# A change to a kernel

A Trainium2 kernel in Tile for eight cores. Each change is traced through the code before it is run; then its result is given, and at the end why.

## The inputs

From the reference program:

~~~python
D_MODEL = 1024
BATCH = 1
SEQ = 512
DEPTH = 1
A_HEADS = 8
A_HEAD_DIM = 64
A_WIDTH = A_HEADS * A_HEAD_DIM
MOBA_BLOCK = 256
MOBA_TOPK = 3
MOBA_QCHUNK = 32
ROPE_THETA = 10000.0
B_HEADS = 4
B_HEAD_DIM = 128
B_WIDTH = B_HEADS * B_HEAD_DIM
MLSTM_CHUNK = 64
CONV_WIDTH = 4
D_FF = ((8 * D_MODEL + 3 * 256 - 1) // (3 * 256)) * 256
NORM_EPS = 1e-6
IN_SIZES = [A_WIDTH, A_WIDTH, A_WIDTH,
            2 * B_WIDTH,
            B_WIDTH, B_WIDTH,
            B_HEADS, B_HEADS,
            D_MODEL, D_MODEL]
IN_WIDTH = sum(IN_SIZES)
IN_SPLITS = [int(s) for s in np.cumsum(IN_SIZES)[:-1]]
kernel_name = "moba_mlstm_gated_hybrid"
_drawn_inputs = setup_float32
def setup_float32(seed: int = 0) -> dict:
    key = jax.random.key(0)
    ks = jax.random.split(key, 16)
    nrm = jax.random.normal
    f32 = jnp.float32
    return {
        "x": nrm(ks[0], (BATCH, SEQ, D_MODEL), f32),
        "norm_mix_g": 1.0 + 0.02 * nrm(ks[1], (DEPTH, D_MODEL), f32),
        "w_in": nrm(ks[2], (DEPTH, D_MODEL, IN_WIDTH), f32) * D_MODEL ** -0.5,
        "conv_w": nrm(ks[3], (DEPTH, CONV_WIDTH, 2 * B_WIDTH), f32) * CONV_WIDTH ** -0.5,
        "b_igate": 0.1 * nrm(ks[4], (DEPTH, B_HEADS), f32),
        "b_fgate": jnp.linspace(3.0, 6.0, B_HEADS, dtype=f32)[None, :] + 0.1 * nrm(ks[5], (DEPTH, B_HEADS), f32),
        "mlstm_norm_g": 1.0 + 0.02 * nrm(ks[6], (DEPTH, B_WIDTH), f32),
        "w_proj_a": nrm(ks[7], (DEPTH, A_WIDTH, D_MODEL), f32) * A_WIDTH ** -0.5,
        "w_proj_b": nrm(ks[8], (DEPTH, B_WIDTH, D_MODEL), f32) * B_WIDTH ** -0.5,
        "w_out": nrm(ks[9], (DEPTH, D_MODEL, D_MODEL), f32) * D_MODEL ** -0.5,
        "norm_ffn_g": 1.0 + 0.02 * nrm(ks[10], (DEPTH, D_MODEL), f32),
        "w_gate_up": nrm(ks[11], (DEPTH, D_MODEL, 2 * D_FF), f32) * D_MODEL ** -0.5,
        "w_down": nrm(ks[12], (DEPTH, D_FF, D_MODEL), f32) * D_FF ** -0.5,
        "norm_final_g": 1.0 + 0.02 * nrm(ks[13], (D_MODEL,), f32),
    }
def setup_float32(seed=0):
    import zlib
    import numpy as np
    out = dict(_drawn_inputs(seed))
    spreads = {}
    factors = {'norm_mix_g': 4.548,
     'b_igate': 64.0,
     'mlstm_norm_g': 21.373,
     'norm_ffn_g': 4.1,
     'norm_final_g': 7.515}
    for name, (base, spread) in spreads.items():
        noise = np.random.default_rng([zlib.crc32(name.encode()), seed]).standard_normal(out[name].shape)
        drawn = base * np.exp(spread * noise) if base else spread * noise
        out[name] = __import__('jax').numpy.asarray(drawn.astype(out[name].dtype))
    for name, factor in factors.items():
        out[name] = (out[name] * factor).astype(out[name].dtype)
    return out
def setup_inputs():
    return {k: jnp.asarray(v).astype(jnp.bfloat16) for k, v in setup_float32(0).items()}
~~~

## The kernel

This version passes the check below. Lines that stand in the diff are not repeated here, as marked.

~~~python
import ml_dtypes
import numpy as np
import concourse.bass as bass
from concourse import mybir
F32 = mybir.dt.float32
BF = mybir.dt.bfloat16
ACT = mybir.ActivationFunctionType
ALU = mybir.AluOpType
AX = mybir.AxisListType
EPS = 1e-6
GROUPS = [list(range(8))]
def input_shard_spec():
    r8 = ("core_a", "core_b", "hbm")
    r4 = ("core_a", "core_b")
    return {
        "b_igate": (None, r4),
        "b_fgate": (None, r4),
        "mlstm_norm_g": (None, r8),
        "w_down": (None, r8, None),
    }
def _tables():
    r = np.arange(128)
    half = 32
    inv = 10000.0 ** (-np.arange(half, dtype=np.float64) / half)
# ... lines 25 to 42 stand in the diff
    V, S, G, PE = nc.vector, nc.scalar, nc.gpsimd, nc.tensor
    tab_bf, tab_f = _tables()
    cbf_d = nc.inline_tensor(tab_bf, name="tab_bf")
    cf_d = nc.inline_tensor(tab_f, name="tab_f")
    ENG = mybir.EngineType
    with tc.sbuf_pool(name="sb", bufs=1) as sb, tc.sbuf_pool(name="tmp", bufs=5) as tmp, \
            tc.psum_pool(name="ps", bufs=8) as pp, \
            tc.manual_schedule(engines={ENG.PE, ENG.DVE, ENG.Activation, ENG.Pool, ENG.SP}):
        def tf(name, shape=(128, 512)):
            return tmp.tile(list(shape), F32, name=name, tag="f")
        def tl(name, shape, dt=BF):
            return sb.tile(shape, dt, name=name)
        def ps(name, shape=(128, 512), dt=F32):
            return pp.tile(list(shape), dt, name=name, tag="p")
        Ya = tl("Ya", [64, 8, 64])
        Yb = tl("Yb", [64, 8, 66])
        Gt = tl("Gt", [128, 8, 2, 64])
# ... lines 60 to 83 stand in the diff
        w1 = tl("w1", [128, 8, 194])
        wqk = tl("wqk", [128, 8, 128])
        wqb = tl("wqb", [128, 8, 128])
# ... lines 87 to 115 stand in the diff
        wb = tl("wb", [128, 4, 1024])
        wo = tl("wo", [128, 8, 1024])
        Wa = ins["w_proj_a"][0].rearrange("(k p) c -> p k c", p=128)
# ... lines 119 to 124 stand in the diff
            for j in range(4):
                ld(xo[h * 64 + j * 16:h * 64 + (j + 1) * 16],
# ... lines 127 to 140 stand in the diff
        WG = ins["w_gate_up"][0].rearrange("(k p) c -> p k c", p=128)
        ld(wg[:], WG[:, :, bass.ds(pid * 352, 352)])
# ... lines 143 to 165 stand in the diff
            sems=13,
        ) as cc:
            s_ya, s_yb, s_g, s_ua, s_ub = cc.sems[:5]
            s_r, s_o = cc.sems[5:9], cc.sems[9:13]
            def a2a_rows(dst, src, sem):
                n = cc.remote_dma_broadcast_einops(dst, src, remote_sem=sem,
# ... lines 172 to 229 stand in the diff
            V.scalar_tensor_tensor(nab[:], xf[:], -1.0, xf[:], op0=ALU.mult, op1=ALU.min)
            ef = tl("ef", [128, 4], F32)
# ... lines 232 to 285 stand in the diff
            for j in range(4):
# ... lines 287 to 331 stand in the diff
                n = 512 - 128 * j
                mp = ps("mp")
                PE.matmul(mp[:, 0:n], kb[:, j * 128:(j + 1) * 128], qb[:, 128 * j:], start=True, stop=True)
# ... lines 335 to 340 stand in the diff
                          start=True, stop=True)
            fm = tl("fm", [128, 4], F32)
            V.tensor_tensor(fm[:], Mcp[:, 0:4], Fs[:], ALU.add)
            V.tensor_scalar(fm[:], fm[:], -85.0, None, op0=ALU.max)
            flo = tl("flo", [128, 4], F32)
            S.activation(flo[:], fm[:], ACT.Exp, scale=-1.0)
# ... lines 347 to 355 stand in the diff
                V.tensor_tensor(zg[:], z[:], rb[:], ALU.mult)
                tg = tf(f"tg{i}")
                S.activation(tg[:], zg[:], ACT.Tanh, scale=0.5)
# ... lines 359 to 389 stand in the diff
                    PE.transpose(t[:, f], src(f), idb[0:64, 0:64])
# ... lines 391 to 400 stand in the diff
                        cc_ = 4 * hf + c
# ... lines 402 to 414 stand in the diff
            G.tensor_tensor(rsb_[:], sqb[:], mhalf[0:64], ALU.pow)
            ybn = tl("ybn", [64, 4, 2, 64])
# ... lines 417 to 442 stand in the diff
                          start=True, stop=True)
            gf = tl("gf", [128, 8], F32)
            G.tensor_copy(gf[:], gf16[:])
            us = [tl(f"u2{h}", [128, 4, 64]) for h in range(2)]
            for h in range(2):
                V.tensor_tensor(us[h][:], up[:, :, h],
                                gf[:, 4 * h:4 * h + 4].unsqueeze(2).to_broadcast([128, 4, 64]), ALU.mult)
                s = (s_ua, s_ub)[h]
                n = cc.remote_dma_broadcast_einops(Uf[h][:], us[h][:].rearrange("c k t -> c (k t)"), remote_sem=s,
# ... lines 452 to 458 stand in the diff
                    for q in range(4):
                        nc.sync.dma_start(
                            out=h1r[h * 64 + q * 16:h * 64 + (q + 1) * 16, j],
                            in_=h1[h * 64 + j * 16:h * 64 + (j + 1) * 16, q * 128:(q + 1) * 128])
            sizes = [128, 128, 96]
            gu = []
            for c in range(3):
                for w in (wg, wu):
                    gu.append((w, c, ps("gu")))
            for h in range(2):
                for w, c, z in gu:
                    for k in range(4):
                        PE.matmul(z[0:sizes[c]], w[:, 4 * h + k, c * 128:c * 128 + sizes[c]],
                                  Uf[h][:, :, k * 64:(k + 1) * 64], start=(h == 0 and k == 0),
                                  stop=(h == 1 and k == 3))
            hT = []
            for c in range(3):
                n = sizes[c]
                sg = tf(f"sg{c}")
                S.activation(sg[0:n], gu[2 * c][2][0:n], ACT.Silu)
                a = tl(f"hT{c}", [128, 4, 8, 16])
                V.tensor_tensor(a[0:n].rearrange("c j s p -> c s j p"),
# ... lines 481 to 506 stand in the diff
                                                   remote_sem=s_o[j], repeat="R (q p) n -> S (R p) q n",
# ... lines 508 to 520 stand in the diff
~~~

## The check

Each version is built for the chip and then run in the instruction-level simulator with its race detector on. The run must end, and the outputs must be finite and agree with the reference within bounds. A version can fail by a data race, a semaphore race, a deadlock, NaN or inf, wrong values, a read of memory that it has not written, or a refusal by the build. The simulator fills memory that was never written with NaN and refuses most reads of bytes that still belong to an earlier tile. Tile gives a tile its slot at its first write; tiles of one tag take their slots in the order in which the code first writes them, while other ready work may be reordered; a deadlock over slots is found when the kernel is built.

## Change 1, to the kernel above

~~~diff
--- before.py
+++ after.py
@@ -25,18 +25,12 @@
     ang = np.arange(512, dtype=np.float64)[None, :] * inv[r % 32][:, None]
     cos = np.cos(ang)
     sin = np.sin(ang) * np.where((r % 64) < 32, 1.0, -1.0)[:, None]
-    ident = np.eye(128)
-    mask = np.where(r[None, :] > r[:, None], -1e30, 0.0)
-    sel = np.zeros((128, 4, 64))
-    m = np.arange(64)
-    for i in range(2):
-        sel[i * 64 + m, i, m] = 1.0
-        sel[i * 64 + (m + 32) % 64, 2 + i, m] = 1.0
-    bf = np.concatenate([ident, mask, sel.reshape(128, 256), cos, sin], axis=1)
-    tri = (r[:, None] <= r[None, :]).astype(np.float32)
+    swap = np.zeros((128, 128))
+    swap[(r // 64) * 64 + (r + 32) % 64, r] = 1.0
+    bf = np.concatenate([swap, cos, sin], axis=1)
     both = (r[:, None] % 64 == r[None, :] % 64).astype(np.float32)
     both16 = (r[:, None] % 16 == r[None, :] % 16).astype(np.float32)
-    f = np.concatenate([ident, tri, np.ones((128, 128)), both, both16], axis=1)
+    f = np.concatenate([both, both16], axis=1)
     return bf.astype(ml_dtypes.bfloat16), f.astype(np.float32)
 def kernel(tc, ins, outs):
     nc = tc.nc
@@ -60,24 +54,15 @@
         Uf = [tl("Ufa", [128, 8, 256]), tl("Ufb", [128, 8, 256])]
         Acc = [tl(f"Acc{j}", [128, 8, 128]) for j in range(4)]
         OutT = [tl(f"OutT{j}", [128, 1024]) for j in range(4)]
-        S.preload_act_table_set("natural_log_exp_and_others")
         x_sb = tl("x_sb", [128, 4, 1024])
         xv = ins["x"][0].rearrange("(j p) c -> p j c", p=128)
-        cbf = tl("cbf", [128, 1536])
-        cf = tl("cf", [128, 512], F32)
+        for q in range(4):
+            nc.scalar.dma_start(out=x_sb[:, :, q * 256:(q + 1) * 256], in_=xv[:, :, q * 256:(q + 1) * 256])
+        S.preload_act_table_set("natural_log_exp_and_others")
         gm16 = tl("gm16", [128, 8])
-        idb = tl("idb", [128, 128])
-        G.memset(idb[:], 1.0)
-        G.affine_select(out=idb[:], in_=idb[:], pattern=[[-1, 128]], compare_op=ALU.is_equal,
-                        fill=0.0, base=0, channel_multiplier=1)
-        for j in range(4):
-            nc.scalar.dma_start(out=x_sb[:, j], in_=xv[:, j])
-            if j == 0:
-                nc.scalar.dma_start(out=gm16[:], in_=ins["norm_mix_g"][0].rearrange("(k p) -> p k", p=128))
-        ident, mask = idb[:], cbf[:, 128:256]
-        sel = cbf[:, 256:512].rearrange("p (a m) -> p a m", a=4)
-        cosT, sinT = cbf[:, 512:1024], cbf[:, 1024:1536]
-        identf, trif, onesf, bothf = (cf[:, i * 128:(i + 1) * 128] for i in range(4))
+        def ld(dst, src):
+            nc.sync.dma_start(out=dst, in_=src)
+        ld(gm16[:], ins["norm_mix_g"][0].rearrange("(k p) -> p k", p=128))
         pid = nc.sync.partition_id()
         hd = pid // 2
         W = ins["w_in"][0].rearrange("(k p) c -> p k c", p=128)
@@ -87,29 +72,22 @@
         wkb = tl("wkb", [128, 8, 128])
         wga = tl("wga", [128, 8, 128])
         wgb = tl("wgb", [128, 8, 128])
-        def ld(dst, src):
-            nc.sync.dma_start(out=dst, in_=src)
-        ld(wqk[:, :, 0:64], W[:, :, bass.ds(pid * 64, 64)])
-        ld(wqk[:, :, 64:128], W[:, :, bass.ds(pid * 64 + 512, 64)])
-        ld(cf[:], cf_d[:, 0:512])
-        ld(w1[:, :, 192:193], W[:, :, bass.ds(hd + 3584, 1)])
-        ld(w1[:, :, 193:194], W[:, :, bass.ds(hd + 3588, 1)])
         ld(w1[:, :, 0:64], W[:, :, bass.ds(pid * 64 + 1024, 64)])
         ld(w1[:, :, 64:128], W[:, :, bass.ds(pid * 64 + 2560, 64)])
         ld(w1[:, :, 128:192], W[:, :, bass.ds(pid * 64 + 3072, 64)])
-        ld(cbf[:, 512:1536], cbf_d[:, 512:1536])
-        ld(cbf[:, 0:512], cbf_d[:, 0:512])
+        ld(w1[:, :, 192:193], W[:, :, bass.ds(hd + 3584, 1)])
+        ld(w1[:, :, 193:194], W[:, :, bass.ds(hd + 3588, 1)])
         ld(wqb[:], W[:, :, bass.ds(hd * 128 + 1536, 128)])
+        ld(wkb[:], W[:, :, bass.ds(hd * 128 + 2048, 128)])
         cw16 = tl("cw16", [128, 2, 4])
         CW = ins["conv_w"][0].rearrange("w c -> c w")
         ld(cw16[:, 0], CW[bass.ds(hd * 128, 128)])
         ld(cw16[:, 1], CW[bass.ds(hd * 128 + 512, 128)])
-        ld(wkb[:], W[:, :, bass.ds(hd * 128 + 2048, 128)])
-        bif16 = tl("bif16", [128, 2])
-        gml16 = tl("gml16", [128, 64])
-        nc.gpsimd.dma_start(out=bif16[:, 0:1], in_=ins["b_igate"][0].partition_broadcast(128))
-        nc.gpsimd.dma_start(out=bif16[:, 1:2], in_=ins["b_fgate"][0].partition_broadcast(128))
-        nc.gpsimd.dma_start(out=gml16[:], in_=ins["mlstm_norm_g"][0].partition_broadcast(128))
+        ld(wqk[:, :, 0:64], W[:, :, bass.ds(pid * 64, 64)])
+        ld(wqk[:, :, 64:128], W[:, :, bass.ds(pid * 64 + 512, 64)])
+        cbf = tl("cbf", [128, 1152])
+        ld(cbf[:], cbf_d[:])
+        swap, cosT, sinT = cbf[:, 0:128], cbf[:, 128:640], cbf[:, 640:1152]
         ld(wga[:], W[:, :, bass.ds(pid * 128 + 3592, 128)])
         ld(wgb[:], W[:, :, bass.ds(pid * 128 + 4616, 128)])
         wa = tl("wa", [128, 4, 1024])
@@ -119,6 +97,8 @@
         Wb = ins["w_proj_b"][0].rearrange("(k p) c -> p k c", p=128)
         Wo = ins["w_out"][0].rearrange("(k p) c -> p k c", p=128)
         for k in range(0, 4, 2):
+            ld(wb[:, k:k + 2], Wb[:, k:k + 2])
+        for k in range(0, 4, 2):
             ld(wa[:, k:k + 2], Wa[:, k:k + 2])
         xo = tl("xo", [128, 512])
         for h in range(2):
@@ -127,14 +107,6 @@
                    ins["x"][0][bass.ds(pid * 16 + j * 128, 16), h * 512:(h + 1) * 512])
         for k in range(0, 8, 2):
             ld(wo[:, k:k + 2], Wo[:, k:k + 2])
-        for k in range(0, 4, 2):
-            ld(wb[:, k:k + 2], Wb[:, k:k + 2])
-        gf16 = tl("gf16", [128, 8])
-        ld(gf16[:], ins["norm_ffn_g"][0].rearrange("(k p) -> p k", p=128))
-        gl16 = tl("gl16", [128, 128])
-        for q in range(8):
-            nc.sync.dma_start(out=gl16[q * 16:(q + 1) * 16],
-                              in_=ins["norm_final_g"][q * 128:(q + 1) * 128].partition_broadcast(16))
         wg = tl("wg", [128, 8, 352])
         wu = tl("wu", [128, 8, 352])
         wd = tl("wd", [128, 3, 1024])
@@ -143,23 +115,56 @@
         ld(wu[:], WG[:, :, bass.ds(pid * 352 + 2816, 352)])
         ld(wd[:, 0:2], ins["w_down"][0][0:256].rearrange("(k p) c -> p k c", p=128))
         ld(wd[0:96, 2], ins["w_down"][0][256:352])
+        idb = tl("idb", [128, 128])
+        G.memset(idb[:], 1.0)
+        G.affine_select(out=idb[:], in_=idb[:], pattern=[[-1, 128]], compare_op=ALU.is_equal,
+                        fill=0.0, base=0, channel_multiplier=1)
+        ident = idb[:]
+        wrm = tl("wrm", [128, 512])
+        V.memset(wrm[:], 0.0)
         zer = tl("zer", [128, 512], F32)
-        G.memset(zer[:], 0.0)
+        V.memset(zer[:], 0.0)
+        onesf = tl("onesf", [128, 128], F32)
+        V.memset(onesf[:], 1.0)
+        zps = [tl(f"zp{i}", [128, 515]) for i in range(2)]
+        for z in zps:
+            V.memset(z[:, 0:3], 0.0)
+        vab = tl("vab", [128, 4, 2, 65])
+        V.memset(vab[:], 1.0)
+        bif16 = tl("bif16", [128, 2])
+        gml16 = tl("gml16", [128, 64])
+        nc.gpsimd.dma_start(out=bif16[:, 0:1], in_=ins["b_igate"][0].partition_broadcast(128))
+        nc.gpsimd.dma_start(out=bif16[:, 1:2], in_=ins["b_fgate"][0].partition_broadcast(128))
+        nc.gpsimd.dma_start(out=gml16[:], in_=ins["mlstm_norm_g"][0].partition_broadcast(128))
+        epsc = tl("epsc", [128, 1], F32)
+        G.memset(epsc[:], EPS)
         mhalf = tl("mhalf", [128, 4], F32)
         G.memset(mhalf[:], -0.5)
-        epsc = tl("epsc", [128, 1], F32)
-        G.memset(epsc[:], EPS)
-        vab = tl("vab", [128, 4, 130])
-        G.memset(vab[:], 1.0)
-        zps = [tl(f"zp{i}", [128, 515]) for i in range(2)]
-        for z in zps:
-            G.memset(z[:, 0:3], 0.0)
+        identf = tl("identf", [128, 128], F32)
+        G.tensor_copy(identf[:], idb[:])
+        trif = tl("trif", [128, 128], F32)
+        G.memset(trif[:], 1.0)
+        G.affine_select(out=trif[:], in_=trif[:], pattern=[[1, 128]], compare_op=ALU.is_ge,
+                        fill=0.0, base=0, channel_multiplier=-1)
+        mask = tl("mask", [128, 128])
+        G.memset(mask[:], 0.0)
+        G.affine_select(out=mask[:], in_=mask[:], pattern=[[-1, 128]], compare_op=ALU.is_ge,
+                        fill=-1e30, base=0, channel_multiplier=1)
         bif = tl("bif", [128, 2], F32)
         G.tensor_copy(bif[:], bif16[:])
         gml = tl("gml", [128, 64], F32)
         G.tensor_scalar(gml[:], gml16[:], 0.5, None, op0=ALU.mult)
         gm = tl("gm", [128, 8], F32)
         V.tensor_copy(gm[:], gm16[:])
+        gf16 = tl("gf16", [128, 8])
+        gl16 = tl("gl16", [128, 128])
+        cf = tl("cf", [128, 256], F32)
+        bothf, cf16 = cf[:, 0:128], cf[:, 128:256]
+        G.dma_start(out=gf16[:], in_=ins["norm_ffn_g"][0].rearrange("(k p) -> p k", p=128))
+        G.dma_start(out=cf[:], in_=cf_d[:])
+        for q in range(8):
+            G.dma_start(out=gl16[q * 16:(q + 1) * 16],
+                        in_=ins["norm_final_g"][q * 128:(q + 1) * 128].partition_broadcast(16))
         with tc.collective(
             replica_groups=GROUPS,
             shared_outs=[Ya[:], Yb[:], Gt[:], Uf[0][:], Uf[1][:]] + [a[:] for a in Acc] + [o[:] for o in OutT],
@@ -172,58 +177,55 @@
                                                    rearrange="R (S p) j f -> S (j p) R f",
                                                    sizes=dict(S=8, p=16))
                 cc.wait_inc(sem, n, acquire=[dst])
+            wm = ps("wm")
+            for _ in range(6):
+                PE.matmul(wm[:], ident, wrm[:], start=True, stop=True)
             uT = tl("uT", [128, 8, 512])
-            ssq = tl("ssq", [128, 4], F32)
-            junk = tl("junk", [128, 1024])
-            for j in range(4):
-                tp = ps("tp", (128, 8, 128), BF)
-                for k in range(8):
-                    PE.transpose(tp[:, k], x_sb[:, j, k * 128:(k + 1) * 128], ident)
-                for q in range(2):
-                    V.tensor_tensor(
-                        uT[:, 4 * q:4 * q + 4, j * 128:(j + 1) * 128], tp[:, 4 * q:4 * q + 4],
-                        gm[:, 4 * q:4 * q + 4].unsqueeze(2).to_broadcast([128, 4, 128]), ALU.mult)
-                S.activation(junk[:], x_sb[:, j], ACT.Square, accum_out=ssq[:, j:j + 1])
+            ssq = tl("ssq", [128, 2, 4], F32)
+            junk = tl("junk", [128, 512])
+            for q in range(4):
+                tp = ps("tp", (128, 2, 512), BF)
+                for i in range(2):
+                    k = 2 * q + i
+                    for j in range(4):
+                        PE.transpose(tp[:, i, j * 128:(j + 1) * 128], x_sb[:, j, k * 128:(k + 1) * 128], ident)
+                    V.tensor_scalar(uT[:, k], tp[:, i], gm[:, k:k + 1], None, op0=ALU.mult)
+                if q % 2:
+                    for j in range(4):
+                        S.activation(junk[:], x_sb[:, j, (q // 2) * 512:(q // 2 + 1) * 512], ACT.Square,
+                                     accum_out=ssq[:, q // 2, j:j + 1])
+            sst = tl("sst", [128, 4], F32)
+            G.tensor_tensor(sst[:], ssq[:, 0], ssq[:, 1], ALU.add)
             lnx = tl("lnx", [128, 4], F32)
             rs = tl("rs", [128, 4], F32)
-            S.activation(lnx[:], ssq[:], ACT.Ln, scale=1.0 / 1024, bias=epsc[:])
+            S.activation(lnx[:], sst[:], ACT.Ln, scale=1.0 / 1024, bias=epsc[:])
             S.activation(rs[:], lnx[:], ACT.Exp, scale=-0.5)
+            rs8 = tl("rs8", [128, 4], F32)
+            G.tensor_scalar(rs8[:], rs[:], 0.125, None, op0=ALU.mult)
+            rsh = tl("rsh", [128, 4], F32)
+            G.tensor_scalar(rsh[:], rs[:], 0.5, None, op0=ALU.mult)
+            dg = tl("dg", [128, 8, 128])
+            G.tensor_tensor(dg[:], ident.unsqueeze(1).to_broadcast([128, 8, 128]),
+                            cw16[:].rearrange("p a b -> p (a b)").unsqueeze(2).to_broadcast([128, 8, 128]), ALU.mult)
             def proj(w):
                 z = ps("z")
                 for k in range(8):
                     PE.matmul(z[:], w[:, k], uT[:, k], start=(k == 0), stop=(k == 7))
                 return z
-            zqk = proj(wqk)
-            rbp = ps("rbp")
-            for j in range(4):
-                PE.matmul(rbp[:, j * 128:(j + 1) * 128], rs[:, j:j + 1].to_broadcast([128, 128]), identf,
-                          start=True, stop=True)
-            rb = tl("rb", [128, 512], F32)
-            S.copy(rb[:], rbp[:])
-            cosr = tl("cosr", [128, 512], F32)
-            sinr = tl("sinr", [128, 512], F32)
-            V.tensor_tensor(cosr[:], cosT, rbp[:], ALU.mult)
-            V.tensor_tensor(sinr[:], sinT, rbp[:], ALU.mult)
             zif = tl("zif", [128, 4, 2], F32)
-            ot = tl("ot", [128, 4, 64], F32)
-            ra = tl("ra", [128, 512])
-            rbb = tl("rbb", [128, 512])
             g1s = [ps("g1", (128, 2, 256)) for _ in range(2)]
             for j in range(4):
                 for k in range(8):
                     PE.matmul(g1s[j // 2][:, j % 2, 0:194], uT[:, k, j * 128:(j + 1) * 128], w1[:, k],
                               start=(k == 0), stop=(k == 7))
+            rbp = ps("rbp")
+            for j in range(4):
+                PE.matmul(rbp[:, j * 128:(j + 1) * 128], rs[:, j:j + 1].to_broadcast([128, 128]), identf[:],
+                          start=True, stop=True)
             for b in range(2):
                 rsb = rs[:, 2 * b:2 * b + 2].unsqueeze(2)
                 V.tensor_tensor(zif[:, 2 * b:2 * b + 2], g1s[b][:, :, 192:194],
                                 rsb.to_broadcast([128, 2, 2]), ALU.mult)
-                if b == 0:
-                    V.tensor_tensor(ra[:], zqk[:], cosr[:], ALU.mult)
-                    V.tensor_tensor(rbb[:], zqk[:], sinr[:], ALU.mult)
-            rps = [ps("rp"), ps("rp")]
-            for i in range(2):
-                PE.matmul(rps[i][0:64], sel[:, i], ra[:], start=True, stop=False)
-                PE.matmul(rps[i][0:64], sel[:, 2 + i], rbb[:], start=False, stop=True)
             xf = tl("xf", [128, 4], F32)
             V.tensor_scalar(xf[:], zif[:, :, 1], bif[:, 1:2], None, op0=ALU.add)
             nab = tl("nab", [128, 4], F32)
@@ -232,54 +234,38 @@
             S.activation(ef[:], nab[:], ACT.Exp)
             l1 = tl("l1", [128, 4], F32)
             S.activation(l1[:], ef[:], ACT.Ln, bias=1.0)
+            rb = tl("rb", [128, 512], F32)
+            S.copy(rb[:], rbp[:])
             S.preload_act_table_set("exp_and_others")
-            qT = tl("qT", [64, 512])
-            kT = tl("kT", [64, 512])
-            S.activation(qT[:], rps[0][0:64], ACT.Copy, scale=0.125)
-            for b in range(2):
-                rsb = rs[:, 2 * b:2 * b + 2].unsqueeze(2)
-                V.tensor_tensor(vab[:, 2 * b:2 * b + 2, 0:64], g1s[b][:, :, 0:64],
-                                rsb.to_broadcast([128, 2, 64]), ALU.mult)
+            def vevac(b):
+                rsb = rs[:, 2 * b:2 * b + 2].unsqueeze(2).unsqueeze(3)
+                V.tensor_tensor(vab[:, 2 * b:2 * b + 2, :, 0:64],
+                                g1s[b][:, :, 0:128].rearrange("p j (a d) -> p j a d", a=2),
+                                rsb.to_broadcast([128, 2, 2, 64]), ALU.mult)
+            vevac(0)
             lf = tl("lf", [128, 4], F32)
             V.scalar_tensor_tensor(lf[:], xf[:], 0.0, l1[:], op0=ALU.min, op1=ALU.subtract)
             inc = tl("inc", [128, 4], F32)
             V.tensor_tensor_scan(inc[:], onesf[:, 0:4], lf[:], 0.0, op0=ALU.mult, op1=ALU.add)
-            V.tensor_copy(kT[:], rps[1][0:64])
-            for b in range(2):
-                rsb = rs[:, 2 * b:2 * b + 2].unsqueeze(2)
-                V.tensor_tensor(vab[:, 2 * b:2 * b + 2, 65:129], g1s[b][:, :, 64:128],
-                                rsb.to_broadcast([128, 2, 64]), ALU.mult)
-                V.tensor_tensor(ot[:, 2 * b:2 * b + 2], g1s[b][:, :, 128:192],
-                                rsb.to_broadcast([128, 2, 64]), ALU.mult)
-            zqb = proj(wqb)
             Fp = ps("Fp")
-            PE.matmul(Fp[:, 0:4], trif, lf[:], start=True, stop=False)
-            PE.matmul(Fp[:, 1:4], onesf, inc[:, 0:3], start=False, stop=True)
+            PE.matmul(Fp[:, 0:4], trif[:], lf[:], start=True, stop=False)
+            PE.matmul(Fp[:, 1:4], onesf[:], inc[:, 0:3], start=False, stop=True)
             Fs = tl("Fs", [128, 4], F32)
             V.tensor_copy(Fs[:], Fp[:, 0:4])
             aa = tl("aa", [128, 4], F32)
             V.scalar_tensor_tensor(aa[:], zif[:, :, 0], bif[:, 0:1], Fs[:], op0=ALU.add, op1=ALU.subtract)
-            dg = tl("dg", [128, 8, 128])
-            V.tensor_tensor(dg[:], ident.unsqueeze(1).to_broadcast([128, 8, 128]),
-                            cw16[:].rearrange("p a b -> p (a b)").unsqueeze(2).to_broadcast([128, 8, 128]), ALU.mult)
+            vevac(1)
+            og = tl("og", [128, 4, 64], F32)
+            for j in range(4):
+                S.activation(og[:, j], g1s[j // 2][:, j % 2, 128:192], ACT.Tanh, scale=rsh[:, j:j + 1])
+            G.tensor_scalar(og[:], og[:], 1.0, None, op0=ALU.add)
+            G.tensor_tensor(og[:], og[:], gml[:].unsqueeze(1).to_broadcast([128, 4, 64]), ALU.mult)
+            zqb = proj(wqb)
             V.tensor_tensor(zps[0][:, 3:515], zqb[:], rb[:], ALU.mult)
-            nmx = tl("nmx", [128, 4], F32)
-            sps, Ps = [], []
-            for j in range(4):
-                n = (j + 1) * 128
-                sp = ps("sp")
-                PE.matmul(sp[:, 0:n], qT[:, j * 128:n], kT[:, 0:n], start=True, stop=False)
-                PE.matmul(sp[:, j * 128:n], ident, mask, start=False, stop=True)
-                V.reduce_max(nmx[:, j:j + 1], sp[:, 0:n], axis=AX.X, negate=True)
-                P = tl(f"P{j}", [128, n])
-                S.activation(P[:], sp[:, 0:n], ACT.Exp, bias=nmx[:, j:j + 1])
-                Ps.append(P)
-            zkb = proj(wkb)
             abp = ps("abp")
             for j in range(4):
-                PE.matmul(abp[:, j * 128:(j + 1) * 128], aa[:, j:j + 1].to_broadcast([128, 128]), identf,
+                PE.matmul(abp[:, j * 128:(j + 1) * 128], aa[:, j:j + 1].to_broadcast([128, 128]), identf[:],
                           start=True, stop=True)
-            V.tensor_tensor(zps[1][:, 3:515], zkb[:], rb[:], ALU.mult)
             Mb = tl("Mb", [128, 512], F32)
             V.tensor_tensor_scan(Mb[:], zer[:], abp[:], 0.0, op0=ALU.max, op1=ALU.max)
             Wm = []
@@ -287,45 +273,22 @@
                 w = tl(f"Wm{j}", [128, 512 - 128 * j], F32)
                 G.affine_select(out=w[:], in_=Mb[:, 128 * j:], pattern=[[1, 512 - 128 * j]],
                                 compare_op=ALU.is_ge, fill=1e30, base=0, channel_multiplier=-1)
+                S.activation(w[:], w[:], ACT.Exp, scale=-1.0, bias=aa[:, j:j + 1])
                 Wm.append(w)
+            zkb = proj(wkb)
+            V.tensor_tensor(zps[1][:, 3:515], zkb[:], rb[:], ALU.mult)
             def conv(i):
                 c = ps("cv")
                 for t in range(4):
                     PE.matmul(c[:], dg[:, 4 * i + t], zps[i][:, t:t + 512], start=(t == 0), stop=(t == 3))
                 th = tf(f"th{i}")
                 S.activation(th[:], c[:], ACT.Tanh, scale=0.5)
-                return c, th
-            def silu(i, c, th):
                 o = tl(f"qkb{i}", [128, 512])
                 V.scalar_tensor_tensor(o[:], th[:], 1.0, c[:], op0=ALU.add, op1=ALU.mult)
                 return o
-            c0 = conv(0)
-            PT = tl("PT", [128, 4, 512])
-            for j in range(4):
-                pt = ps("pt", (128, 4, 128), BF)
-                for s in range(j + 1):
-                    PE.transpose(pt[:, s], Ps[j][:, s * 128:(s + 1) * 128], ident)
-                V.tensor_copy(PT[:, 0:j + 1, j * 128:(j + 1) * 128], pt[:, 0:j + 1])
-            c1 = conv(1)
-            qb = silu(0, *c0)
-            kb = silu(1, *c1)
-            for j in range(4):
-                S.activation(Wm[j][:], Wm[j][:], ACT.Exp, scale=-1.0, bias=aa[:, j:j + 1])
-            og = tl("og", [128, 4, 64], F32)
-            S.activation(og[:], ot[:], ACT.Tanh, scale=0.5)
-            G.tensor_scalar(og[:], og[:], 1.0, None, op0=ALU.add)
-            G.tensor_tensor(og[:], og[:], gml[:].unsqueeze(1).to_broadcast([128, 4, 64]), ALU.mult)
-            zga = proj(wga)
-            yp = ps("yp", (128, 4, 128))
-            for j in range(4):
-                for s in range(j + 1):
-                    PE.matmul(yp[:, j, 0:65], PT[:, s, j * 128:(j + 1) * 128], vab[:, s, 0:65],
-                              start=(s == 0), stop=(s == j))
-            ry = tl("ry", [128, 4, 1], F32)
-            V.reciprocal(ry[:], yp[:, :, 64:65])
-            ya = tl("ya", [128, 4, 64])
-            V.tensor_tensor(ya[:], yp[:, :, 0:64], ry[:].to_broadcast([128, 4, 64]), ALU.mult)
-            a2a_rows(Ya[:], ya[:], s_ya)
+            qb = conv(0)
+            kb = conv(1)
+            zqk = proj(wqk)
             csc = 0.25 * 128 ** -0.5
             Pm = []
             for j in range(4):
@@ -335,6 +298,10 @@
                 p = tl(f"Pm{j}", [128, n])
                 V.scalar_tensor_tensor(p[:], mp[:, 0:n], csc, Wm[j][:], op0=ALU.mult, op1=ALU.mult)
                 Pm.append(p)
+            ra = tl("ra", [128, 512])
+            rbb = tl("rbb", [128, 512])
+            V.tensor_tensor(ra[:], zqk[:], cosT, ALU.mult)
+            V.tensor_tensor(rbb[:], zqk[:], sinT, ALU.mult)
             Mcp = ps("Mcp")
             for j in range(4):
                 PE.matmul(Mcp[:, j:j + 1], Mb[0:1, j * 128:(j + 1) * 128], onesf[0:1, 0:1],
@@ -347,9 +314,31 @@
             np_ = ps("np", (128, 4, 128))
             for j in range(4):
                 for s in range(j + 1):
-                    PE.matmul(np_[:, j, 0:65], Pm[s][:, (j - s) * 128:(j - s + 1) * 128], vab[:, s, 65:130],
+                    PE.matmul(np_[:, j, 0:65], Pm[s][:, (j - s) * 128:(j - s + 1) * 128], vab[:, s, 1],
                               start=(s == 0), stop=(s == j))
-            zgb = proj(wgb)
+            rp = ps("rp")
+            PE.matmul(rp[:], ident, ra[:], start=True, stop=False)
+            PE.matmul(rp[:], swap, rbb[:], start=False, stop=True)
+            den = tl("den", [128, 4, 1], F32)
+            V.scalar_tensor_tensor(den[:], np_[:, :, 64:65], -1.0, np_[:, :, 64:65], op0=ALU.mult, op1=ALU.max)
+            V.tensor_tensor(den[:], den[:], flo[:].unsqueeze(2), ALU.max)
+            rd = tl("rd", [128, 4, 1], F32)
+            V.reciprocal(rd[:], den[:])
+            hb = tl("hb", [128, 4, 64], F32)
+            V.tensor_tensor(hb[:], np_[:, :, 0:64], rd[:].to_broadcast([128, 4, 64]), ALU.mult)
+            qT = tl("qT", [64, 512])
+            kT = tl("kT", [64, 512])
+            S.copy(qT[:], rp[0:64])
+            V.tensor_tensor(kT[:], rp[64:128], rb[64:128], ALU.mult)
+            hss = tl("hss", [128, 4, 1], F32)
+            for j in range(4):
+                S.activation(junk[:, 0:64], hb[:, j], ACT.Square, scale=128 ** -0.5, accum_out=hss[:, j])
+            yb = tl("yb", [128, 4, 66])
+            V.tensor_tensor(yb[:, :, 0:64], hb[:], og[:], ALU.mult)
+            V.tensor_scalar(yb[:, :, 64:65], hss[:], EPS / 2, None, op0=ALU.add)
+            V.scalar_tensor_tensor(yb[:, :, 65:66], hss[:], EPS / 2, yb[:, :, 64:65], op0=ALU.add, op1=ALU.subtract)
+            a2a_rows(Yb[:], yb[:], s_yb)
+            zga = proj(wga)
             gt = tl("gt", [128, 8, 2, 64])
             def gate(i, z):
                 zg = tf(f"zg{i}")
@@ -359,31 +348,46 @@
                 G.tensor_scalar(gt[:, :, i].rearrange("c s (j p) -> c j s p", j=4),
                                 tg[:].rearrange("c (j s p) -> c j s p", j=4, s=8),
                                 0.5, 0.5, op0=ALU.mult, op1=ALU.add)
-            den = tl("den", [128, 4, 1], F32)
-            V.tensor_copy(den[:], np_[:, :, 64:65])
-            V.scalar_tensor_tensor(den[:], den[:], -1.0, den[:], op0=ALU.mult, op1=ALU.max)
-            V.tensor_tensor(den[:], den[:], flo[:].unsqueeze(2), ALU.max)
-            rd = tl("rd", [128, 4, 1], F32)
-            V.reciprocal(rd[:], den[:])
-            hb = tl("hb", [128, 4, 64], F32)
-            V.tensor_tensor(hb[:], np_[:, :, 0:64], rd[:].to_broadcast([128, 4, 64]), ALU.mult)
-            yb = tl("yb", [128, 4, 66])
-            hsq = tl("hsq", [128, 4, 64], F32)
-            V.tensor_tensor(hsq[:], hb[:], hb[:], ALU.mult)
-            hss = tl("hss", [128, 4], F32)
-            V.reduce_sum(hss[:], hsq[:], axis=AX.X)
-            V.tensor_scalar(hss[:], hss[:], 1.0 / 128, EPS / 2, op0=ALU.mult, op1=ALU.add)
-            V.tensor_copy(yb[:, :, 64:65], hss[:].unsqueeze(2))
-            V.tensor_tensor(yb[:, :, 65:66], hss[:].unsqueeze(2), yb[:, :, 64:65], ALU.subtract)
-            V.tensor_tensor(yb[:, :, 0:64], hb[:], og[:], ALU.mult)
-            a2a_rows(Yb[:], yb[:], s_yb)
+            nmx = tl("nmx", [128, 4], F32)
+            sps, Ps = [], []
+            for j in range(4):
+                n = (j + 1) * 128
+                sp = ps("sp")
+                PE.matmul(sp[:, 0:n], qT[:, j * 128:n], kT[:, 0:n], start=True, stop=False)
+                PE.matmul(sp[:, j * 128:n], ident, mask[:], start=False, stop=True)
+                V.reduce_max(nmx[:, j:j + 1], sp[:, 0:n], axis=AX.X, negate=True)
+                sps.append(sp)
+                if j % 2:
+                    V.tensor_tensor(nmx[:, j - 1:j + 1], nmx[:, j - 1:j + 1], rs8[:, j - 1:j + 1], ALU.mult)
+                    for i in (j - 1, j):
+                        n = (i + 1) * 128
+                        P = tl(f"P{i}", [128, n])
+                        S.activation(P[:], sps[i][:, 0:n], ACT.Exp, scale=rs8[:, i:i + 1], bias=nmx[:, i:i + 1])
+                        Ps.append(P)
             gate(0, zga)
+            zgb = proj(wgb)
+            PT = tl("PT", [128, 4, 512])
+            for j in range(4):
+                pt = ps("pt", (128, 4, 128), BF)
+                for s in range(j + 1):
+                    PE.transpose(pt[:, s], Ps[j][:, s * 128:(s + 1) * 128], ident)
+                V.tensor_copy(PT[:, 0:j + 1, j * 128:(j + 1) * 128], pt[:, 0:j + 1])
+            yp = ps("yp", (128, 4, 128))
+            for j in range(4):
+                for s in range(j + 1):
+                    PE.matmul(yp[:, j, 0:65], PT[:, s, j * 128:(j + 1) * 128], vab[:, s, 0],
+                              start=(s == 0), stop=(s == j))
+            ry = tl("ry", [128, 4, 1], F32)
+            V.reciprocal(ry[:], yp[:, :, 64:65])
+            ya = tl("ya", [128, 4, 64])
+            V.tensor_tensor(ya[:], yp[:, :, 0:64], ry[:].to_broadcast([128, 4, 64]), ALU.mult)
+            a2a_rows(Ya[:], ya[:], s_ya)
             gate(1, zgb)
             i_g = cc.remote_dma_broadcast_einops(Gt[:].rearrange("c r a f -> c r (a f)"),
                                                  gt[:].rearrange("c r a f -> c r (a f)"), remote_sem=s_g,
                                                  rearrange="R c S f -> S c R f")
             cc.wait_inc(s_g, i_g, acquire=[Gt[:]])
-            S.preload_act_table_set("silu_and_others")
+            S.preload_act_table_set("abs_reciprocal_sqrt_and_small")
             def tr64(src, name):
                 t = ps("t64", (128, 4, 64), BF)
                 for f in range(4):
@@ -391,10 +395,8 @@
                 d = tl(name, [128, 4, 64])
                 S.copy(d[:], t[:])
                 return d
-            hp = ps("hp")
-            PE.matmul(hp[:], ident, xo[:], start=True, stop=False)
-            def mproj(w, yT, i, stop):
-                m = tl(f"m{i}", [128, 8, 64])
+            def mz(w, yT):
+                zs = []
                 for hf in range(2):
                     z = ps("mz", (128, 4, 64))
                     for c in range(4):
@@ -402,13 +404,8 @@
                         for k in range(4):
                             PE.matmul(z[:, c], w[:, k, cc_ * 128:(cc_ + 1) * 128], yT[:, k],
                                       start=(k == 0), stop=(k == 3))
-                    V.tensor_tensor(m[:, 4 * hf:4 * hf + 4], z[:], Gt[:, 4 * hf:4 * hf + 4, i], ALU.mult)
-                for k in range(8):
-                    for h in range(2):
-                        PE.matmul(hp[h * 64:(h + 1) * 64], m[:, k], wo[:, k, h * 512:(h + 1) * 512],
-                                  start=False, stop=(stop and k == 7))
-            yaT = tr64(lambda f: Ya[:, 2 * f:2 * f + 2].rearrange("t r d -> t (r d)"), "yaT")
-            mproj(wa, yaT, 0, False)
+                    zs.append(z)
+                return zs
             sqb = tl("sqb", [64, 4], F32)
             V.reduce_sum(sqb[:], Yb[:, :, 64:66].rearrange("t (h e) o -> t h e o", e=2), axis=AX.XY)
             rsb_ = tl("rsb", [64, 4], F32)
@@ -417,26 +414,37 @@
             for h in range(4):
                 V.tensor_scalar(ybn[:, h], Yb[:, 2 * h:2 * h + 2, 0:64], rsb_[:, h:h + 1], None, op0=ALU.mult)
             ybT = tr64(lambda f: ybn[:, f].rearrange("t e d -> t (e d)"), "ybT")
-            mproj(wb, ybT, 1, True)
-            def rstd(src, tag, n):
-                sq = tl("sq" + tag, [128, 1], F32)
-                jk = tl("jk" + tag, [128, n])
-                S.activation(jk[:], src, ACT.Square, accum_out=sq[:])
-                return sq
-            def rstd2(sq, tag, comb):
-                p = ps("hs")
-                PE.matmul(p[:, 0:1], comb, sq[:], start=True, stop=True)
-                m = tl("m" + tag, [128, 1], F32)
-                V.tensor_scalar(m[:], p[:, 0:1], 1.0 / 1024, EPS, op0=ALU.mult, op1=ALU.add)
-                r = tl("r" + tag, [128, 1], F32)
-                G.tensor_tensor(r[:], m[:], mhalf[:, 0:1], ALU.pow)
-                return r
-            sq1 = rstd(hp[:], "1", 512)
+            zb2 = mz(wb, ybT)
+            yaT = tr64(lambda f: Ya[:, 2 * f:2 * f + 2].rearrange("t r d -> t (r d)"), "yaT")
+            za2 = mz(wa, yaT)
+            hps = [ps("hp", (128, 256)) for _ in range(2)]
+            for b in range(2):
+                PE.matmul(hps[b][:], ident, xo[:, b * 256:(b + 1) * 256], start=True, stop=False)
+            ma = tl("ma", [128, 8, 64])
+            mb = tl("mb", [128, 8, 64])
+            for m, z, i in ((mb, zb2, 1), (ma, za2, 0)):
+                for hf in range(2):
+                    V.tensor_tensor(m[:, 4 * hf:4 * hf + 4], z[hf][:], Gt[:, 4 * hf:4 * hf + 4, i], ALU.mult)
+                    if i == 0:
+                        V.tensor_tensor(m[:, 4 * hf:4 * hf + 4], m[:, 4 * hf:4 * hf + 4],
+                                        mb[:, 4 * hf:4 * hf + 4], ALU.add)
             h1b = tl("h1b", [128, 512])
-            V.tensor_copy(h1b[:], hp[:])
-            r1 = rstd2(sq1, "1", bothf)
+            sq1 = tl("sq1", [128, 2], F32)
+            for b in range(2):
+                for k in range(8):
+                    for h in range(2):
+                        PE.matmul(hps[b][h * 64:(h + 1) * 64], ma[:, k],
+                                  wo[:, k, h * 512 + b * 256:h * 512 + (b + 1) * 256],
+                                  start=False, stop=(k == 7))
+                S.activation(junk[:, 0:256], hps[b][:], ACT.Square, accum_out=sq1[:, b:b + 1])
+                V.tensor_copy(h1b[:, b * 256:(b + 1) * 256], hps[b][:])
+            hs = ps("hs")
+            for b in range(2):
+                PE.matmul(hs[:, 0:1], bothf, sq1[:, b:b + 1], start=(b == 0), stop=(b == 1))
+            r1 = tl("r1", [128, 1], F32)
+            S.activation(r1[:], hs[:, 0:1], ACT.Abs_reciprocal_sqrt, scale=1.0 / 1024, bias=epsc[:])
             dg1 = tl("dg1", [128, 128])
-            V.tensor_scalar(dg1[:], ident, r1[:], None, op0=ALU.mult)
+            S.activation(dg1[:], ident, ACT.Copy, scale=r1[:])
             up = ps("up", (128, 4, 2, 64))
             for c in range(4):
                 PE.matmul(up[:, c].rearrange("p h t -> p (h t)"), h1b[:, c * 128:(c + 1) * 128], dg1[:],
@@ -452,7 +460,9 @@
                                                    repeat="R c f -> S c R f")
                 cc.wait_inc(s, n, acquire=[Uf[h][:]])
             h1 = tl("h1", [128, 512], F32)
-            S.copy(h1[:], hp[:])
+            for b in range(2):
+                S.copy(h1[:, b * 256:(b + 1) * 256], hps[b][:])
+            S.preload_act_table_set("silu_and_others")
             h1r = tl("h1r", [128, 4, 128], F32)
             for h in range(2):
                 for j in range(4):
@@ -481,26 +491,35 @@
                                 gu[2 * c + 1][2][0:n].rearrange("c (s j p) -> c s j p", s=8, j=4),
                                 sg[0:n].rearrange("c (s j p) -> c s j p", s=8, j=4), ALU.mult)
                 hT.append(a)
-            def down(j):
-                part = tl(f"part{j}", [128, 8, 128])
+            S.preload_act_table_set("abs_reciprocal_sqrt_and_small")
+            dz = {}
+            def down(j, cs):
                 for h in range(2):
-                    z = ps("dz")
-                    for c in range(3):
+                    if (j, h) not in dz:
+                        dz[j, h] = ps("dz")
+                    z = dz[j, h]
+                    for c in cs:
                         n = sizes[c]
                         PE.matmul(z[:], hT[c][0:n, j].rearrange("c s p -> c (s p)"),
                                   wd[0:n, c, h * 512:(h + 1) * 512], start=(c == 0), stop=(c == 2))
+            def send_part(j):
+                part = tl(f"part{j}", [128, 8, 128])
+                for h in range(2):
                     (S.copy if h == 0 else V.tensor_copy)(
-                        part[:, 4 * h:4 * h + 4].rearrange("p q n -> p (q n)"), z[:])
+                        part[:, 4 * h:4 * h + 4].rearrange("p q n -> p (q n)"), dz[j, h][:])
                 a2a_rows(Acc[j][:], part[:], s_r[j])
-            def fin1(j):
+            def fin(j):
                 fp = ps("fp", (128, 128))
                 for r in range(8):
                     PE.matmul(fp[:], ident, Acc[j][:, r], start=(r == 0), stop=(r == 7))
                 h2 = tl(f"h2{j}", [128, 128], F32)
                 V.tensor_tensor(h2[:], fp[:], h1r[:, j], ALU.add)
-                return h2, rstd(h2[:], f"2{j}", 128)
-            def fin2(j, h2, sq):
-                r2 = rstd2(sq, f"2{j}", cf16[:])
+                sq = tl(f"sq2{j}", [128, 1], F32)
+                S.activation(junk[:, 0:128], h2[:], ACT.Square, accum_out=sq[:])
+                p = ps("hs")
+                PE.matmul(p[:, 0:1], cf16, sq[:], start=True, stop=True)
+                r2 = tl(f"r2{j}", [128, 1], F32)
+                S.activation(r2[:], p[:, 0:1], ACT.Abs_reciprocal_sqrt, scale=1.0 / 1024, bias=epsc[:])
                 ob = tl(f"ob{j}", [128, 128])
                 V.scalar_tensor_tensor(ob[:], h2[:], r2[:], gl16[:], op0=ALU.mult, op1=ALU.mult)
                 n = cc.remote_dma_broadcast_einops(OutT[j][:].rearrange("p (q n) -> p q n", q=8), ob[:],
@@ -508,13 +527,14 @@
                                                    sizes=dict(q=8))
                 cc.wait_inc(s_o[j], n, acquire=[OutT[j][:]])
                 nc.sync.dma_start(out=outs[0][0, j * 128:(j + 1) * 128], in_=OutT[j][:])
-            cf16 = tl("cf16", [128, 128], F32)
-            nc.sync.dma_start(out=cf16[:], in_=cf_d[:, 512:640])
-            down(0)
-            down(1)
-            down(2)
-            f0 = fin1(0)
-            down(3)
-            fin2(0, *f0)
-            for j in range(1, 4):
-                fin2(j, *fin1(j))
+            down(0, (0, 1))
+            down(1, (0, 1))
+            down(0, (2,))
+            send_part(0)
+            down(1, (2,))
+            send_part(1)
+            for j in (2, 3):
+                down(j, (0, 1, 2))
+                send_part(j)
+            for j in range(4):
+                fin(j)
~~~

### Trace

1. The diff, in order.
   - `_tables`: the bf16 table becomes `swap, cos, sin` (1152 columns), the fp32 table `both, both16` (256).
   - Loads: x in four column slices on `nc.scalar`, weights reordered on `nc.sync`, `gf16`, `cf`, `gl16` moved to `G`.
   - Constants: `identf`, `trif`, `mask`, `onesf` built on chip; `vab` becomes [128,4,2,65].
   - Norm: `tp` (128,2,512) BF, `ssq` [128,2,4], new `sst`, `rs8`, `rsh`, and `wm`.
   - mLSTM moves before attention; `zqk`, `rp`, `qT`, `kT` come later. `den`, `hss`, `yb` are rewritten.
   - Attention scale moves into the Exp. `Yb` is sent before `Ya`.
   - Tail: `mz`, two `hps`, `Abs_reciprocal_sqrt`, `down(j, cs)`, `send_part`, `fin`. All PSUM tiles share tag `p`, 8 slots.

2. Tables. `swap[(r // 64) * 64 + (r + 32) % 64, r] = 1.0`: for r=0 row 32, for r=40 row 8, for r=100 row 64+4=68. A matmul gives `lhsT.T @ rhs`, so output row m takes `rbb` at its partner in the same half, as `sel[:, 2 + i]` did. Columns 128+512+512=1152 match `cbf` and the slices 0:128, 128:640, 640:1152. `cf` is 256 wide, `bothf` and `cf16` its halves. Closed.

3. Built masks. `trif` keeps 1 where f-p>=0, that is row<=column, as the old `tri`. `mask` keeps 0 where p-f>=0 and fills -1e30 where the key is past the query, as before. `identf` copies `idb` after its select. Each is written before its reader under that name.

4. x and norm. Slice q holds columns 256q to 256q+255; the transposes of trip q use k=2q and 2q+1, the same columns. At q=1 the Square reads columns 0:512, at q=3 512:1024, both loaded. `ssq[:, q // 2, j:j+1]` fills all eight entries before `sst`. `tp` takes 2*512*2=2048 bytes, one bank. Could PE transpose `tp[:, 1]` while VectorE reads `tp[:, 0]`? Same-bank accesses of two engines within a tensor are serialized, so no.

5. `vab`. The memset sets 1.0 and `vevac(b)` writes columns 0:64 of both halves from `g1s[b][:, :, 0:128]`; column 64 stays 1 in each. `vab[:, s, 0]` and `vab[:, s, 1]` are 65 wide, as the old slices. The broadcast of `rs` matches (128,2,2,64), three free dimensions. The gate uses `scale=rsh[:, j:j+1]`, which is 0.5*rs, equal to the old product.

6. Attention scaling. q is left without its norm; `kT` takes `rb[64:128]`; the Exp has `scale=rs8`, 0.125*rs per query. `nmx` is minus the maximum times `rs8`, so the exponent is rs8*(s-max). Scaled -1e30 stays far below. `kT` reads `rp[64:128]` (PSUM) and `rb[64:128]` (SBUF): one input from each memory, both starting at 64. Closed.

7. PSUM slots. Does a first write wait for a tile whose reader comes later behind that write? At the scores, `zga` and four `sp` are held: 5. In the tail, four `mz`, two `t64`, two `hp` make 8, and the `t64` tiles are copied by ScalarE before the `mz` that follow them. For the MLP, two `hp` and six `gu` make 8; `hs` and `up` have readers that need no `gu` tile, and `h1` frees the `hp` tiles before the Silus. Four `dz` open while chunk 2 holds two `gu`: 6. Through `send_part(3)` the older `dz` are copied out in order. No cycle over slots.

8. Accumulation groups. `dz` gets `start` at c=0 and `stop` at c=2, in its own bank per (j, h), so interleaving clears no other group's bits. The same holds for the two `hps`. `g1s` packs two groups in a bank, but the first is finished before the second starts. Closed.

9. The denominator. The old code read
   `V.tensor_copy(den[:], np_[:, :, 64:65])` and then `V.scalar_tensor_tensor(den[:], den[:], -1.0, den[:], ...)`, both inputs in SBUF. The new line is
   `V.scalar_tensor_tensor(den[:], np_[:, :, 64:65], -1.0, np_[:, :, 64:65], op0=ALU.mult, op1=ALU.max)`.
   Is each operand legal? `np_` comes from `ps("np", (128, 4, 128))`, so it is PSUM, and both tensor inputs are `np_`. The Trainium skill on PSUM allows a VectorE instruction at most one tensor input from PSUM; with two, the second reads as zeros and the chip reports no error. The exceptions are pointer scalars and the match-value pairs; neither covers this instruction, whose scalar is the immediate -1.0.
   Numerically the line wants max(-n, n). With the second read as zero it gives max(-n, 0). For a row with n=5 and `flo`=0.1 the denominator becomes 0.1 in place of 5, and `hb` is 50 times too large. The later norm over the head cancels a per-row factor only if it is common to the whole row of one head; here `rd` is one value per row and head, and the two cores of a head compute the same one. So the row norm removes most of that factor while EPS stays small against it. The line therefore breaks an operand rule outright, while its damage to the values may be partly hidden.

10. Other VectorE lines. `lf` takes `xf` and `l1`, the conv output `th` and `c`, `p` takes `mp` and `Wm`, the products in `m` take `z` and `Gt`: each has at most one PSUM tensor. `yb` 65:66 takes `hss` and `yb`, both SBUF. Only the `den` line has two.

11. `hss`. Square with scale 128**-0.5 and `accum_out=hss[:, j]` gives sum/128; EPS/2 is added once to column 64 and once in the residual, so their sum equals the old value. `junk` is written by ScalarE alone.

12. Tail. `sq1` has two columns summed by two matmuls with `bothf` into one `hs` column, then scale 1/1024 and bias `epsc` give the same root. Each `preload_act_table_set` stands before its function. `ma` is the sum of both gated products, so a single `wo` product replaces two. The sends keep separate semaphores `s_ya`, `s_yb`, `s_r[j]`, `s_o[j]`, one send each, so no wait is met by another's increment. The lines that choose the issuing engine are left out.

13. Weighing. Slots, groups, semaphores, indices and scaling close. The one finding is step 9: two PSUM tensor inputs on one VectorE instruction, certain on every schedule. A build check on operands would meet it before any value exists; failing such a check it could only show as wrong values, softened by the norm, or not at all. The forecast is a refusal of that line, held with moderate confidence because the builder's own check is not printed.

Verdict before the run: the build refuses it (chance of passing: 40 in 100).

### Result

The version was refused by the build.

~~~text
AssertionError: scalar_tensor_tensor: in0 and in1 cannot both be in PSUM; an instruction reads at most one non-scalar input from PSUM (copy one to SBUF first)
~~~

## Trying a fix

Step 9 found this fault: in the `den` line, `in0` and `in1` are both `np_[:, :, 64:65]`, a PSUM tile. A repair can bring the column into SBUF before the multiply and max; `den` itself can hold the copy. No other printed VectorE line pairs two PSUM tensors.

~~~diff
--- before.py
+++ after.py
@@ -321,5 +321,6 @@
             PE.matmul(rp[:], swap, rbb[:], start=False, stop=True)
             den = tl("den", [128, 4, 1], F32)
-            V.scalar_tensor_tensor(den[:], np_[:, :, 64:65], -1.0, np_[:, :, 64:65], op0=ALU.mult, op1=ALU.max)
+            V.tensor_copy(den[:], np_[:, :, 64:65])
+            V.scalar_tensor_tensor(den[:], den[:], -1.0, den[:], op0=ALU.mult, op1=ALU.max)
             V.tensor_tensor(den[:], den[:], flo[:].unsqueeze(2), ALU.max)
             rd = tl("rd", [128, 4, 1], F32)
~~~

`V.tensor_copy` reads PSUM alone, and the next line then takes both inputs from `den` in SBUF, giving max(-n, n) in place. No tile or PSUM slot is added, and `np_` keeps its later reader `hb`. The refusal stopped the build early, so the moved activation tables, `Abs_reciprocal_sqrt`, and the slot order of the tail remain untested. They are the main risk, but the printed code shows no second fault. Chance of passing: 77 in 100.

The patched version passed the check.

The pass confirms that the `den` lines build and that the outputs agree with the reference within bounds; the patched version was not run on a chip. It does not prove each moved part alone. The patch cures the fault and gives up only the direct two-input read of `np_`, bringing back one VectorE copy. The second line could also keep `np_[:, :, 64:65]` as in0 and read the copy in `den` as in1.

## Why change 1 failed

A VectorE instruction may take at most one tensor input from PSUM; the Trainium skill's page on PSUM gives this limit, and the builder enforces it. The immediate -1.0 does not count. Before the change, `V.tensor_copy(den[:], np_[:, :, 64:65])` was the sole PSUM read of these lines, and the `scalar_tensor_tensor` after it read `den` twice from SBUF. The change dropped that copy.

On a chip. The build refuses this version, so no program exists and nothing reaches a chip.

The trace in hindsight. The forecast was right. Step 9 decided it, and step 10's sweep, "Only the `den` line has two", holds on recount of the printed VectorE lines. The step 9 figures hold under the page's zero read: max(-5, 0) is 0, then `flo` gives 0.1, and 5/0.1 is 50; how far the later norm would hide it was not run. Step 13's doubt, that the builder's check is not printed, is settled by the message. Step 12's last sentence is false: the line numbers of the kernel and the diff join without a gap, so no line is left out, and no printed send names an engine. The other changed parts stand in the patched version, whose pass fits the closures of steps 2 to 8, 11 and 12.

To carry over. When a change removes a copy from PSUM to SBUF and lets a VectorE instruction read the PSUM tile directly, count its tensor inputs in PSUM: one tile passed as both in0 and in1 counts as two.
